# Two-layer trunk: gated linear attention, dilated windowed attention, memory attention

A Trainium2 kernel in Tile, and a series of changes to it. Each change is traced through the code, then its result is given.

The first layer walks 16 blocks of 128 tokens: `ga` normalises and transposes a block, `pre_a` to `pre_d` project it and `gla` carries the state S forward; a second pass (`a2_q`, `a2_gate`, `a2_branch`, `a2_out`) adds memory attention and the gate, stores x1 in DRAM and fills the resident h2T. The second layer runs nine units of windowed attention over three strides, with `gate_unit` and `mem_unit` writing gated branches to DRAM, and the last stage applies the output projection and the final norm. Matmuls issued through `mm3` take F16 or F32R high and low halves (three products), and `load_w` scales the F16 weights by a power of two. SBUF pools are stacked from a left and a right side, and each pool holds bufs slots for every tag, each tile rounded up to 32 bytes a partition, while it is open. Semaphores come from the recorded tile accesses, and a tile of a full tag waits until an earlier tile's last reader has finished.

## The inputs

The reference program's inputs, by name, type and shape:

~~~text
x: float32 [1, 2048, 1024]
mem: float32 [1, 256, 1024]
mem_norm_w: float32 [1024]
norm_w: float32 [2, 1024]
w_memkv: float32 [2, 1024, 512]
w_out: float32 [2, 1024, 1024]
w_in_a: float32 [1, 1024, 2832]
w_gate_up: float32 [1, 16, 384]
b_gate: float32 [1, 384]
gla_norm_w: float32 [1, 192]
w_in_b: float32 [1, 1024, 8192]
final_norm_w: float32 [1024]
~~~

## The kernel

This version passes the check below.

~~~python
import math
from contextlib import ExitStack
import concourse.bass as bass
import concourse.tile as tile
from concourse import mybir
F32 = mybir.dt.float32
F32R = mybir.dt.float32r
F16 = mybir.dt.float16
BF16 = mybir.dt.bfloat16
I32 = mybir.dt.int32
AF = mybir.ActivationFunctionType
ALU = mybir.AluOpType
AX = mybir.AxisListType
P = 128
T = 2048
D = 1024
KT = 8
NB = 16
EPS = 1e-6
HA = 4
DK = 96
DV = 192
NMEM = 256
SQ = 2.0 ** -16
SP = 2.0 ** 14
NEG = -3.0e38
GROUPS = ((1, 16), (4, 4), (16, 1))
SWAP = [(i + 16) % 32 for i in range(32)]
def trunk(ctx, tc, a, out):
    nc = tc.nc
    PE, V, A, G, SY = nc.tensor, nc.vector, nc.scalar, nc.gpsimd, nc.sync
    uid = [0]
    def tl(pool, shape, dt, tag):
        uid[0] += 1
        return pool.tile(shape, dt, name=f"{tag}_{uid[0]}", tag=tag)
    def pool(name, bufs=1, side="left", space=None):
        kw = {"space": space} if space is not None else {"side": side}
        return tc.tile_pool(name=name, bufs=bufs, **kw)
    PS = bass.MemoryType.PSUM
    ps_mm = ctx.enter_context(pool("ps_mm", 2, space=PS))
    ps_tr = ctx.enter_context(pool("ps_tr", 2, space=PS))
    ps_g = ctx.enter_context(pool("ps_g", 2, space=PS))
    ps_o = ctx.enter_context(pool("ps_o", 2, space=PS))
    dram = ctx.enter_context(pool("dram", 1, space=bass.MemoryType.DRAM))
    cp = ctx.enter_context(pool("const", 1))
    sp = ctx.enter_context(pool("small", 4))
    stg = ctx.enter_context(pool("stg", 1))
    def bank(p_):
        return tl(p_, [P, 512], F32, p_.name)
    def cload(name, shape, dt=F32, src=None):
        t = tl(cp, shape, dt, name)
        SY.dma_start(t, a[name] if src is None else src)
        return t
    A.preload_act_table_set("natural_log_exp_and_others")
    ident = cload("ident", [P, P])
    ones = tl(cp, [P, P], F32, "ones")
    G.memset(ones, 1.0)
    eps = tl(cp, [P, 1], F32, "eps")
    G.memset(eps, EPS)
    one1 = tl(cp, [P, 1], F32, "one1")
    G.memset(one1, 1.0)
    def bcast_row(ap, n):
        return bass.AP(tensor=ap.tensor, offset=ap.offset, ap=[[0, P], [1, n]])
    def pow2(dst_s, dst_inv, src, lo, target):
        e = tl(sp, [P, 1], F32, "p2e")
        V.tensor_scalar(out=e, in0=src, scalar1=lo, scalar2=None, op0=ALU.max)
        V.tensor_scalar(out=e.bitcast(I32), in0=e.bitcast(I32), scalar1=0x7F800000,
                        scalar2=None, op0=ALU.bitwise_and)
        V.tensor_scalar(out=dst_inv, in0=e, scalar1=1.0 / target, scalar2=None, op0=ALU.mult)
        V.reciprocal(dst_s, dst_inv)
    def colsum(src):
        t = bank(ps_tr)
        PE.matmul(t[:, 0:1], ones, src, start=True, stop=True)
        return t[:, 0:1]
    def load_w(wt, srcs, n, invh, staging, tag):
        raw = tl(staging, [P, KT, n], F32, tag)
        for c0, ap in srcs:
            m = ap.shape[1]
            v = ap.rearrange("(k p) n -> p k n", p=P)
            for k0 in (0, 4):
                SY.dma_start(raw[:, k0:k0 + 4, c0:c0 + m], v[:, k0:k0 + 4, :])
        rm = tl(sp, [P, 1], F32, "rm")
        V.tensor_reduce(out=rm, in_=raw.rearrange("p k n -> p (k n)"), axis=AX.X,
                        op=ALU.max, apply_absolute_value=True)
        tot = colsum(rm)
        s = tl(sp, [P, 1], F32, "ws")
        inv = tl(cp, [P, 1], F32, f"winv{uid[0]}")
        pow2(s, inv, tot, 2.0 ** -20, 2.0 ** 13)
        A.activation(out=wt[:, 0], in_=raw, func=AF.Copy, scale=s)
        V.scalar_tensor_tensor(out=wt[:, 1], in0=raw, scalar=s, in1=wt[:, 0],
                               op0=ALU.mult, op1=ALU.subtract)
        if invh is not None:
            V.tensor_tensor(out=inv, in0=inv, in1=invh, op=ALU.mult)
        return inv
    def load_w256(ap, invh, wpool, spool=None):
        wt = tl(wpool, [P, 2, KT, 256], F16, "w")
        return wt, load_w(wt, [(0, ap)], 256, invh, spool or stg, "stg")
    def rstd_of(ss, n, dim):
        t = tl(sp, [P, n], F32, f"rs{n}")
        A.activation(out=t, in_=ss, func=AF.Ln, scale=1.0 / dim, bias=eps)
        A.activation(out=t, in_=t, func=AF.Exp, scale=-0.5)
        return t
    def rowss(x, junkp):
        j = tl(junkp, [P, D], BF16, "e")
        ss = tl(sp, [P, 1], F32, "ss")
        A.activation(out=j, in_=x, func=AF.Square, accum_out=ss)
        return ss
    def split_T(src, n, emit):
        for k0 in range(0, n, 4):
            k1 = min(k0 + 4, n)
            t = bank(ps_tr)
            for k in range(k0, k1):
                PE.transpose(t[:, (k - k0) * P:(k - k0 + 1) * P], src[:, k * P:(k + 1) * P], ident)
            emit(k0, k1, t[:, :(k1 - k0) * P])
    def mm3(o, sh, sl, mh, ml, first, last):
        PE.matmul(o, sh, mh, start=first, stop=False)
        PE.matmul(o, sh, ml, start=False, stop=False)
        PE.matmul(o, sl, mh, start=False, stop=last)
    def proj(o, hT, wt, c0, n):
        for k in range(KT):
            mm3(o, hT[:, 0, k, :], hT[:, 1, k, :], wt[:, 0, k, c0:c0 + n], wt[:, 1, k, c0:c0 + n],
                k == 0, k == KT - 1)
    def mem_kv(i, memT, kt_, vm, spools):
        wk = tl(spools[0], [P, KT, 256], F32, "stg")
        SY.dma_start(wk, a["w_memkv"][i, :, 0:256].rearrange("(k p) n -> p k n", p=P))
        wv = tl(spools[1], [P, KT, 256], F32, "stg")
        SY.dma_start(wv, a["w_memkv"][i, :, 256:512].rearrange("(k p) n -> p k n", p=P))
        t = bank(ps_mm)
        for pr in range(2):
            for k in range(KT):
                PE.matmul(t[:, pr * 256:(pr + 1) * 256], wk[:, k, pr * P:(pr + 1) * P], memT[:, k, :],
                          start=k == 0, stop=k == KT - 1)
        V.tensor_copy(kt_.rearrange("p a b -> p (a b)"), t)
        t = bank(ps_mm)
        for m in range(2):
            for k in range(KT):
                PE.matmul(t[:, m * 256:(m + 1) * 256], memT[:, k, m * P:(m + 1) * P], wv[:, k, :],
                          start=k == 0, stop=k == KT - 1)
        V.tensor_copy(vm.rearrange("p a b -> p (a b)"), t)
    def mem_attn(kt_, vm, qm, om, wk, tg):
        qmT = tl(wk, [P, 256], F32, tg[0])
        def emit(k0, k1, t):
            V.tensor_copy(qmT, t)
        split_T(qm, 2, emit)
        den = tl(sp, [P, 4], F32, "mden")
        mx = tl(sp, [P, 4], F32, "mmx")
        ps = []
        for hh in range(2):
            s = bank(ps_g)
            for pr in range(2):
                PE.matmul(s[:, pr * 256:(pr + 1) * 256], qmT[hh * 64:(hh + 1) * 64, pr * P:(pr + 1) * P],
                          kt_[hh * 64:(hh + 1) * 64, pr, :], start=True, stop=True)
            m2 = mx[:, hh * 2:hh * 2 + 2]
            V.tensor_reduce(out=m2, in_=s.rearrange("p (a b) -> p a b", a=2), axis=AX.X, op=ALU.max)
            V.tensor_scalar(out=m2, in0=m2, scalar1=-0.125, scalar2=None, op0=ALU.mult)
            p_ = tl(wk, [P, 512], F32, tg[1 + hh])
            ps.append(p_)
            for pr in range(2):
                j = pr * 2 + hh
                A.activation(out=p_[:, pr * 256:(pr + 1) * 256], in_=s[:, pr * 256:(pr + 1) * 256],
                             func=AF.Exp, scale=0.125, bias=m2[:, pr:pr + 1], accum_out=den[:, j:j + 1])
        o = bank(ps_g)
        for hh in range(2):
            def emit2(k0, k1, t, hh=hh):
                A.activation(out=ps[hh], in_=t, func=AF.Copy)
            split_T(ps[hh], 4, emit2)
            pt = ps[hh]
            for pr in range(2):
                j = pr * 2 + hh
                for m in range(2):
                    PE.matmul(o[:, j * 64:(j + 1) * 64], pt[:, (pr * 2 + m) * P:(pr * 2 + m + 1) * P],
                              vm[:, m, j * 64:(j + 1) * 64], start=m == 0, stop=m == 1)
        V.reciprocal(den, den)
        for j in range(4):
            V.tensor_scalar(out=om[:, j * 64:(j + 1) * 64], in0=o[:, j * 64:(j + 1) * 64],
                            scalar1=den[:, j:j + 1], scalar2=None, op0=ALU.mult)
    def silu(ps, n, inv, neg, dst, wk):
        e = tl(wk, [P, 512], F32, "e")
        for c0 in range(0, n, 512 if len(inv) == 1 else 256):
            j = c0 // 256
            w = min(n, 512) if len(inv) == 1 else 256
            V.tensor_scalar(out=e[:, c0:c0 + w], in0=ps[:, c0:c0 + w], scalar1=neg[j], scalar2=87.0,
                            op0=ALU.mult, op1=ALU.min)
        A.activation(out=e[:, :n], in_=e[:, :n], func=AF.Exp)
        A.activation(out=e[:, :n], in_=e[:, :n], func=AF.Ln, bias=one1)
        A.activation(out=e[:, :n], in_=e[:, :n], func=AF.Exp, scale=-1.0)
        for c0 in range(0, n, 512 if len(inv) == 1 else 256):
            j = c0 // 256
            w = min(n, 512) if len(inv) == 1 else 256
            V.scalar_tensor_tensor(out=dst[:, c0:c0 + w], in0=ps[:, c0:c0 + w], scalar=inv[j],
                                   in1=e[:, c0:c0 + w], op0=ALU.mult, op1=ALU.mult)
    def neg_of(inv):
        t = tl(cp, [P, 1], F32, f"neg{uid[0]}")
        V.tensor_scalar(out=t, in0=inv, scalar1=-1.0, scalar2=None, op0=ALU.mult)
        return t
    x, w_in_a, w_in_b = a["x"], a["w_in_a"], a["w_in_b"]
    hT_d = [tl(dram, [P, 2, KT, P], F16, f"hTd{b}") for b in range(NB)]
    og_d = [tl(dram, [P, 768], F32, f"ogd{b}") for b in range(NB)]
    x1_d = tl(dram, [T, D], F32, "x1d")
    o_d = [[tl(dram, [P, T], F32, f"od{h}_{g}") for g in range(3)] for h in range(6)]
    st_d = [tl(dram, [2, 3, T], F32, f"std{h}") for h in range(6)]
    f_d = [tl(dram, [4, 3, 512], F32, f"fd{h}") for h in range(6)]
    kv_d = tl(dram, [2, P, 512], F32, "kvd")
    br_d = [tl(dram, [P, T], F32, f"brd{k}") for k in range(KT)]
    pa_ctx = ctx.enter_context(ExitStack())
    ca = pa_ctx.enter_context(pool("ca", 1))
    wp = pa_ctx.enter_context(pool("wpa", 5))
    sga = pa_ctx.enter_context(pool("sga", 1))
    KT0 = tl(ca, [P, 2, NMEM], F32, "KT0")
    V0 = tl(ca, [P, 2, 256], F32, "V0")
    def norm_w_scaled(i, p_):
        nwb = tl(p_, [P, D], F32, f"nwb{i}")
        SY.dma_start(nwb, bcast_row(a["norm_w"][i], D))
        m = tl(sp, [P, 1], F32, "rm")
        V.tensor_reduce(out=m, in_=nwb, axis=AX.X, op=ALU.max, apply_absolute_value=True)
        s = tl(sp, [P, 1], F32, "ws")
        inv = tl(cp, [P, 1], F32, f"invh{i}")
        pow2(s, inv, m, 2.0 ** -20, 2.0 ** 9)
        V.tensor_scalar(out=nwb, in0=nwb, scalar1=s, scalar2=None, op0=ALU.mult)
        return nwb, inv
    with ExitStack() as c1:
        k0 = c1.enter_context(pool("k0", 1, "right"))
        w1 = c1.enter_context(pool("w1", 1, "right"))
        s1 = c1.enter_context(pool("s1", 1, "right"))
        k1 = c1.enter_context(pool("k1", 2, "right"))
        k2 = c1.enter_context(pool("k2", 1, "right"))
        def load_x(b):
            xt = tl(k1, [P, D], F32, "x")
            SY.dma_start(xt, x[b * P:(b + 1) * P, :])
            return xt
        xts = {0: load_x(0)}
        nw0, invh0 = norm_w_scaled(0, k0)
        xts[1] = load_x(1)
        def lw1(c0, n, spool):
            wt = tl(w1, [P, 2, KT, n], F16, f"w1_{c0}")
            return wt, load_w(wt, [(0, w_in_a[:, c0:c0 + n])], n, invh0, spool, "stg")
        wv2, iv2 = lw1(1280, 272, s1)
        wv0, iv0 = lw1(768, 256, stg)
        wv1, iv1 = lw1(1024, 256, sga)
        wk1, ik1 = lw1(512, 256, s1)
        wqk, iqk = lw1(256, 256, stg)
        wq0, iq0 = lw1(0, 256, sga)
        iqs = tl(cp, [P, 2], F32, "iqs")
        for j, i_ in ((0, iq0), (1, iqk)):
            V.tensor_scalar(out=iqs[:, j:j + 1], in0=i_, scalar1=DK ** -0.5, scalar2=None, op0=ALU.mult)
        wgu = tl(k0, [17, 384], F32, "wgu")
        SY.dma_start(wgu[0:16, :], a["w_gate_up"])
        SY.dma_start(wgu[16:17, :], a["b_gate"])
        gnw = tl(ca, [P, DV], F32, "gnw")
        SY.dma_start(gnw, bcast_row(a["gla_norm_w"][0], DV))
        tri = tl(k0, [P, P], F32, "tri")
        SY.dma_start(tri, a["tri"])
        rev = tl(k0, [P, P], F32, "rev")
        SY.dma_start(rev, a["rev"])
        ind = tl(k0, [P, 2], F32, "ind")
        SY.dma_start(ind, a["ind"])
        cmask = tl(k0, [P, P], I32, "cmask")
        SY.dma_start(cmask, a["cmask"])
        ATs = []
        for i in range(2):
            t = tl(k0, [P, 512], F32, f"AT{i}")
            G.memset(t, 0.0)
            ATs.append(t)
        S = tl(k1, [DK, HA, DV], F32, "S")
        G.memset(S, 0.0)
        def ga(b):
            xt = xts.pop(b)
            if b + 2 < NB:
                xts[b + 2] = load_x(b + 2)
            r = rstd_of(rowss(xt, k2), 1, D)
            V.scalar_tensor_tensor(out=xt, in0=xt, scalar=r, in1=nw0, op0=ALU.mult, op1=ALU.mult)
            hT = tl(k1, [P, 2, KT, P], F16, "hT")
            def emit(k0, k1_, t):
                hi = hT[:, 0, k0:k1_, :].rearrange("p k n -> p (k n)")
                A.activation(out=hi, in_=t, func=AF.Copy)
                V.tensor_tensor(out=hT[:, 1, k0:k1_, :].rearrange("p k n -> p (k n)"), in0=t, in1=hi,
                                op=ALU.subtract)
            split_T(xt, KT, emit)
            SY.dma_start(hT_d[b], hT)
            return hT
        def pre_a(hT):
            v = tl(k1, [P, 768], F32, "v")
            p0 = bank(ps_mm)
            proj(p0[:, :272], hT, wv2, 0, 272)
            gl = tl(k2, [P, 16], F32, "gl")
            V.tensor_scalar(out=gl, in0=p0[:, 256:272], scalar1=iv2, scalar2=None, op0=ALU.mult)
            A.activation(out=v[:, 512:768], in_=p0[:, :256], func=AF.Copy, scale=iv2)
            t = bank(ps_tr)
            PE.transpose(t[:16, :P], gl, ident)
            glT = tl(k2, [32, P], F32, "glT")
            G.memset(glT, 1.0)
            V.tensor_copy(glT[0:16, :], t[:16, :P])
            z = bank(ps_g)
            PE.matmul(z[:, :384], glT[0:17, :], wgu, start=True, stop=True)
            la = tl(k2, [P, 384], F32, "la")
            A.activation(out=la, in_=z[:, :384], func=AF.Abs)
            A.activation(out=la, in_=la, func=AF.Exp, scale=-1.0)
            A.activation(out=la, in_=la, func=AF.Ln, bias=one1)
            V.scalar_tensor_tensor(out=la, in0=z[:, :384], scalar=0.0, in1=la, op0=ALU.min,
                                   op1=ALU.subtract)
            bb = bank(ps_g)
            PE.matmul(bb[:, :384], tri, la, start=True, stop=True)
            eb = tl(k1, [P, 384], F32, "eb")
            enb = tl(k1, [P, 384], F32, "enb")
            elb = tl(k1, [P, 384], F32, "elb")
            A.activation(out=enb, in_=bb[:, :384], func=AF.Exp, scale=-1.0)
            A.activation(out=eb, in_=bb[:, :384], func=AF.Exp)
            br = bank(ps_g)
            PE.matmul(br[:, :384], rev, la, start=True, stop=True)
            A.activation(out=elb, in_=br[:, :384], func=AF.Exp)
            dc = bank(ps_g)
            for h in range(HA):
                PE.matmul(dc[:DK, 2 * h:2 * h + 2], la[:, h * DK:(h + 1) * DK], ind, start=True, stop=True)
            dec = tl(k1, [DK, 8], F32, "dec")
            A.activation(out=dec, in_=dc[:DK, 0:8], func=AF.Exp)
            return hT, (v, eb, enb, elb, dec)
        def pre_b(hT, r):
            v = r[0]
            p1 = bank(ps_mm)
            proj(p1[:, 0:256], hT, wv0, 0, 256)
            A.activation(out=v[:, 0:256], in_=p1[:, 0:256], func=AF.Copy, scale=iv0)
            proj(p1[:, 256:512], hT, wv1, 0, 256)
            A.activation(out=v[:, 256:512], in_=p1[:, 256:512], func=AF.Copy, scale=iv1)
        def scaled(dst, ps, inv):
            V.scalar_tensor_tensor(out=dst, in0=ps, scalar=inv, in1=dst, op0=ALU.mult, op1=ALU.mult)
        def pre_c(hT, r):
            v, eb, enb, elb, dec = r
            p2 = bank(ps_mm)
            proj(p2[:, 0:256], hT, wk1, 0, 256)
            scaled(enb[:, 128:384], p2[:, 0:256], ik1)
            scaled(elb[:, 128:384], p2[:, 0:256], ik1)
        def pre_d(hT, r):
            v, eb, enb, elb, dec = r
            p3 = bank(ps_mm)
            proj(p3[:, 256:512], hT, wqk, 0, 256)
            scaled(enb[:, 0:128], p3[:, 384:512], iqk)
            scaled(elb[:, 0:128], p3[:, 384:512], iqk)
            scaled(eb[:, 256:384], p3[:, 256:384], iqs[:, 1:2])
            proj(p3[:, 0:256], hT, wq0, 0, 256)
            scaled(eb[:, 0:256], p3[:, 0:256], iqs[:, 0:1])
        def gla(b, r, S):
            v, eb, enb, elb, dec = r
            qT = tl(k1, [DK, 512], F32, "qT")
            kT = tl(k1, [DK, 512], F32, "kT")
            for src, dst, on_act in ((enb, kT, True), (eb, qT, False)):
                t = bank(ps_tr)
                for h in range(HA):
                    PE.transpose(t[:DK, h * P:(h + 1) * P], src[:, h * DK:(h + 1) * DK], ident)
                if on_act:
                    A.activation(out=dst, in_=t[:DK, :], func=AF.Copy)
                else:
                    V.tensor_copy(dst, t[:DK, :])
            am = bank(ps_g)
            for h in range(HA):
                PE.matmul(am[:, h * P:(h + 1) * P], kT[:, h * P:(h + 1) * P], qT[:, h * P:(h + 1) * P],
                          start=True, stop=True)
            AT = ATs[b % 2]
            V.copy_predicated(AT.rearrange("p (h i) -> p h i", h=HA),
                              cmask.unsqueeze(1).to_broadcast([P, HA, P]),
                              am.rearrange("p (h i) -> p h i", h=HA))
            Ss = [S]
            for c in range(2):
                Sn = tl(k1, [DK, HA, DV], F32, "S")
                for hp in range(2):
                    t = bank(ps_g)
                    for hh in range(2):
                        h = hp * 2 + hh
                        PE.matmul(t[:DK, hh * DV:(hh + 1) * DV], elb[c * 64:(c + 1) * 64, h * DK:(h + 1) * DK],
                                  v[c * 64:(c + 1) * 64, h * DV:(h + 1) * DV], start=True, stop=True)
                    for hh in range(2):
                        h = hp * 2 + hh
                        V.scalar_tensor_tensor(out=Sn[:, h, :], in0=Ss[-1][:, h, :],
                                               scalar=dec[:, 2 * h + c:2 * h + c + 1],
                                               in1=t[:DK, hh * DV:(hh + 1) * DV], op0=ALU.mult, op1=ALU.add)
                Ss.append(Sn)
                if c == 0:
                    ob = [bank(ps_o), bank(ps_o)]
                    for h in range(HA):
                        o = ob[h // 2][:, (h % 2) * DV:(h % 2 + 1) * DV]
                        PE.matmul(o, AT[:, h * P:(h + 1) * P], v[:, h * DV:(h + 1) * DV], start=True, stop=False)
                        for cc in range(2):
                            PE.matmul(o[cc * 64:(cc + 1) * 64, :],
                                      qT[:, h * P + cc * 64:h * P + (cc + 1) * 64], Ss[cc][:, h, :],
                                      start=False, stop=True)
            ss = tl(sp, [P, 4], F32, "ss4")
            oj = tl(k2, [P, DV], BF16, "oj")
            for h in range(HA):
                A.activation(out=oj, in_=ob[h // 2][:, (h % 2) * DV:(h % 2 + 1) * DV], func=AF.Square,
                             accum_out=ss[:, h:h + 1])
            r4 = rstd_of(ss, 4, DV)
            og = tl(k1, [P, 768], F32, "og")
            for h in range(HA):
                V.scalar_tensor_tensor(out=og[:, h * DV:(h + 1) * DV],
                                       in0=ob[h // 2][:, (h % 2) * DV:(h % 2 + 1) * DV],
                                       scalar=r4[:, h:h + 1], in1=gnw, op0=ALU.mult, op1=ALU.mult)
            SY.dma_start(og_d[b], og)
            return Ss[-1]
        pres = {}
        hs = [ga(0), ga(1)]
        for b in range(2):
            pres[b] = pre_a(hs[b])
        for f in (pre_b, pre_c, pre_d):
            for b in range(2):
                f(*pres[b])
        w2 = []
        wo = []
        for b in range(NB):
            hT = ga(b + 2) if b + 2 < NB else None
            S = gla(b, pres.pop(b)[1], S)
            if hT is not None:
                pres[b + 2] = pre_a(hT)
                for f in (pre_b, pre_c, pre_d):
                    f(*pres[b + 2])
            if b == 1:
                memT = tl(s1, [P, KT, NMEM], F32, "stg")
                mnw = tl(k2, [P, D], F32, "mnw")
                SY.dma_start(mnw, bcast_row(a["mem_norm_w"], D))
                mts = tl(sga, [P, 2, D], F32, "stg")
                for m in range(2):
                    mt = mts[:, m, :]
                    SY.dma_start(mt, a["mem"][m * P:(m + 1) * P, :])
                    r = rstd_of(rowss(mt, k2), 1, D)
                    V.scalar_tensor_tensor(out=mt, in0=mt, scalar=r, in1=mnw, op0=ALU.mult, op1=ALU.mult)
                    def emit(k0_, k1_, t, m=m):
                        V.tensor_copy(memT[:, k0_:k1_, m * P:(m + 1) * P], t.rearrange("p (k n) -> p k n", n=P))
                    split_T(mt, KT, emit)
                mem_kv(0, memT, KT0, V0, (stg, sga))
                tk = tl(k2, [P, 2, 256], F32, "e")
                tv = tl(k2, [P, 2, 256], F32, "e2")
                mem_kv(1, memT, tk, tv, (stg, sga))
                SY.dma_start(kv_d[0], tk.rearrange("p a b -> p (a b)"))
                SY.dma_start(kv_d[1], tv.rearrange("p a b -> p (a b)"))
            if 2 <= b < 7:
                c0 = 1552 if b == 2 else 1808 + (b - 3) * 256
                w2.append(load_w256(w_in_a[:, c0:c0 + 256], invh0, wp, stg if b % 2 else sga))
    ch = ctx.enter_context(ExitStack())
    h2p = ch.enter_context(pool("h2p", 1, "right"))
    h2T = tl(h2p, [P, 2, KT, T], F16, "h2T")
    with ExitStack() as c2:
        wo_p = c2.enter_context(pool("wo", 1, "right"))
        k1 = c2.enter_context(pool("a2k1", 2, "right"))
        k2 = c2.enter_context(pool("a2k2", 1, "right"))
        for j in range(4):
            wt = tl(wo_p, [P, 2, KT, 256], F16, f"wo{j}")
            wo.append((wt, load_w(wt, [(0, a["w_out"][0, :, j * 256:(j + 1) * 256])], 256, None,
                                  (stg, sga)[j % 2], "stg")))
        nw1, invh1 = norm_w_scaled(1, ca)
        wqm, iqm = w2[0]
        gneg = [neg_of(i) for _, i in w2[1:]]
        iwo = tl(cp, [P, 4], F32, "iwo")
        for j in range(4):
            V.tensor_copy(iwo[:, j:j + 1], wo[j][1])
        bmix = tl(cp, [P, 1], F32, "bmix")
        rm = tl(sp, [P, 1], F32, "rm")
        V.tensor_reduce(out=rm, in_=V0.rearrange("p a b -> p (a b)"), axis=AX.X, op=ALU.max,
                        apply_absolute_value=True)
        tot = colsum(rm)
        V.tensor_reduce(out=bmix, in_=gnw, axis=AX.X, op=ALU.max, apply_absolute_value=True)
        V.tensor_scalar(out=bmix, in0=bmix, scalar1=14.0, scalar2=None, op0=ALU.mult)
        V.tensor_tensor(out=bmix, in0=tot, in1=bmix, op=ALU.max)
        def a2_q(b):
            hT = tl(k1, [P, 2, KT, P], F16, "hT")
            SY.dma_start(hT, hT_d[b])
            pq = bank(ps_mm)
            proj(pq[:, :256], hT, wqm, 0, 256)
            qm = tl(k2, [P, 256], F32, "qm")
            A.activation(out=qm, in_=pq[:, :256], func=AF.Copy, scale=iqm)
            om = tl(k1, [P, 256], F32, "om")
            mem_attn(KT0, V0, qm, om, k2, ("qmT", "mp", "mpt"))
            return hT, om
        def a2_gate(hT):
            sg = tl(k1, [P, D], F32, "sg")
            for gh in range(2):
                pg = bank(ps_mm)
                for j in range(2):
                    proj(pg[:, j * 256:(j + 1) * 256], hT, w2[1 + gh * 2 + j][0], 0, 256)
                silu(pg, 512, [w2[1 + gh * 2 + j][1] for j in range(2)],
                     gneg[gh * 2:gh * 2 + 2], sg[:, gh * 512:(gh + 1) * 512], k2)
            gm = tl(sp, [P, 1], F32, "gm")
            V.tensor_reduce(out=gm, in_=sg, axis=AX.X, op=ALU.max, apply_absolute_value=True)
            V.tensor_tensor(out=gm, in0=gm, in1=bmix, op=ALU.mult)
            st = tl(sp, [P, 1], F32, "stok")
            it = tl(sp, [P, 1], F32, "itok")
            pow2(st, it, gm, 2.0 ** -40, 2.0 ** 14)
            cj = tl(sp, [P, 4], F32, "cj")
            V.tensor_scalar(out=cj, in0=iwo, scalar1=it, scalar2=None, op0=ALU.mult)
            return sg, st, cj
        def a2_branch(b, om, sg, st):
            og = tl(k2, [P, 768], F32, "og")
            SY.dma_start(og, og_d[b])
            V.scalar_tensor_tensor(out=sg[:, 0:768], in0=og, scalar=st, in1=sg[:, 0:768], op0=ALU.mult,
                                   op1=ALU.mult)
            V.scalar_tensor_tensor(out=sg[:, 768:1024], in0=om, scalar=st, in1=sg[:, 768:1024], op0=ALU.mult,
                                   op1=ALU.mult)
            bT = tl(k2, [P, 2, KT, P], F16, "bT")
            def emit(k0, k1_, t):
                hi = bT[:, 0, k0:k1_, :].rearrange("p k n -> p (k n)")
                A.activation(out=hi, in_=t, func=AF.Copy)
                V.tensor_tensor(out=bT[:, 1, k0:k1_, :].rearrange("p k n -> p (k n)"), in0=t, in1=hi,
                                op=ALU.subtract)
            split_T(sg, KT, emit)
            return bT
        def a2_out(b, bT, cj):
            xt = tl(k1, [P, D], F32, "x")
            SY.dma_start(xt, x[b * P:(b + 1) * P, :])
            for gh in range(2):
                po = bank(ps_o)
                for j in range(2):
                    jj = gh * 2 + j
                    proj(po[:, j * 256:(j + 1) * 256], bT, wo[jj][0], 0, 256)
                    V.scalar_tensor_tensor(out=xt[:, jj * 256:(jj + 1) * 256], in0=po[:, j * 256:(j + 1) * 256],
                                           scalar=cj[:, jj:jj + 1], in1=xt[:, jj * 256:(jj + 1) * 256],
                                           op0=ALU.mult, op1=ALU.add)
            SY.dma_start(x1_d[b * P:(b + 1) * P, :], xt)
            r = rstd_of(rowss(xt, k2), 1, D)
            V.scalar_tensor_tensor(out=xt, in0=xt, scalar=r, in1=nw1, op0=ALU.mult, op1=ALU.mult)
            def emit(k0, k1_, t):
                tv = t.rearrange("p (k n) -> p k n", n=P)
                hi = h2T[:, 0, k0:k1_, b * P:(b + 1) * P]
                A.activation(out=hi, in_=tv, func=AF.Copy)
                V.tensor_tensor(out=h2T[:, 1, k0:k1_, b * P:(b + 1) * P], in0=tv, in1=hi, op=ALU.subtract)
            split_T(xt, KT, emit)
        hT, om = a2_q(0)
        gt = a2_gate(hT)
        for b in range(NB):
            bT = a2_branch(b, om, gt[0], gt[1])
            cj = gt[2]
            if b + 1 < NB:
                hT, om = a2_q(b + 1)
            a2_out(b, bT, cj)
            if b + 1 < NB:
                gt = a2_gate(hT)
    pa_ctx.close()
    def vblk(t, g, j):
        nph, nb = GROUPS[g]
        return t.rearrange("p (l f) -> p f l", f=nph)[:, j // nb, (j % nb) * P:(j % nb + 1) * P]
    def perm(t, g):
        return t if g == 0 else t.rearrange("p (l f) -> p f l", f=GROUPS[g][0])
    def gdst(t, g, c):
        if g == 0:
            return t[:, c * 512:(c + 1) * 512]
        f = GROUPS[g][0]
        n = 512 // f
        return t.rearrange("p (f l) -> p f l", f=f)[:, :, c * n:(c + 1) * n]
    cb = ctx.enter_context(pool("cb", 1))
    masks = {}
    for nm, n in (("mw", 256), ("mf", P)):
        masks[nm] = tl(cb, [P, n], F32, nm)
        SY.dma_start(masks[nm], a[nm])
    rope = tl(cb, [P, T // 2], F32, "rope")
    SY.dma_start(rope, a["rope"])
    c3 = ctx.enter_context(ExitStack())
    gk = c3.enter_context(pool("gk", 1))
    bk = c3.enter_context(pool("bk", 2))
    wp = c3.enter_context(pool("wpb", 4))
    c4 = c3.enter_context(ExitStack())
    vp = c4.enter_context(pool("vp", 2))
    qp = c4.enter_context(pool("qp", 2))
    fsc = {}
    def wbase(u):
        return u[1] * 2304 + u[0] * 256
    def load_qk(u):
        base = wbase(u)
        wq, iq = load_w256(w_in_b[:, base:base + 256], invh1, wp)
        wk, ik = load_w256(w_in_b[:, base + 768:base + 1024], invh1, wp)
        sc = tl(cp, [P, 1], F32, f"sc{u}")
        V.tensor_scalar(out=sc, in0=iq, scalar1=ik, scalar2=(128.0 ** -0.5) / (SQ * SQ), op0=ALU.mult,
                        op1=ALU.mult)
        return wq, wk, sc, neg_of(sc)
    def load_v(u):
        base = wbase(u)
        wv, iv = load_w256(w_in_b[:, base + 1536:base + 1792], invh1, wp)
        f = tl(cp, [P, 1], F32, f"fsc{u}")
        V.tensor_scalar(out=f, in0=iv, scalar1=1.0 / (SQ * SP), scalar2=None, op0=ALU.mult)
        fsc[u] = f
        return wv
    def proj_v(u, wv):
        g = u[1]
        vts = []
        for half in range(2):
            vt = tl(vp, [P, 2, 8, 256], F16, "v")
            vts.append(vt)
            for j2 in range(4):
                t = bank(ps_mm)
                for jj in range(2):
                    j = half * 8 + j2 * 2 + jj
                    o = t[:, jj * 256:(jj + 1) * 256]
                    for k in range(KT):
                        mm3(o, vblk(h2T[:, 0, k, :], g, j), vblk(h2T[:, 1, k, :], g, j),
                            wv[:, 0, k, :], wv[:, 1, k, :], k == 0, k == KT - 1)
                hi = vt[:, 0, j2 * 2:j2 * 2 + 2, :].rearrange("p a b -> p (a b)")
                A.activation(out=hi, in_=t, func=AF.Copy, scale=SQ)
                V.scalar_tensor_tensor(out=vt[:, 1, j2 * 2:j2 * 2 + 2, :].rearrange("p a b -> p (a b)"),
                                       in0=t, scalar=SQ, in1=hi, op0=ALU.mult, op1=ALU.subtract)
        return vts
    def proj_qk(u, i, w_):
        g = u[1]
        qk = []
        for w, nm in ((w_[0], "q"), (w_[1], "k")):
            dst = tl(qp, [P, 2, T], F16, nm)
            qk.append(dst)
            for c in range(4):
                cs = slice(c * 512, (c + 1) * 512)
                t = bank(ps_mm)
                for k in range(KT):
                    mm3(t, w[:, 0, k, i * P:(i + 1) * P], w[:, 1, k, i * P:(i + 1) * P],
                        h2T[:, 0, k, cs], h2T[:, 1, k, cs], k == 0, k == KT - 1)
                sh = tl(bk, [P, 512], F32, "sh")
                r0 = 64 * (c // 2)
                rc = rope[r0:r0 + 32, (c % 2) * 512:(c % 2 + 1) * 512]
                rs = rope[r0 + 32:r0 + 64, (c % 2) * 512:(c % 2 + 1) * 512]
                sw = sh[r0 + 32:r0 + 64, :]
                V.stream_shuffle(sw, t[0:32, :], SWAP)
                G.tensor_tensor(out=sw, in0=sw, in1=rs, op=ALU.mult)
                V.tensor_tensor(out=t[0:32, :], in0=t[0:32, :], in1=rc, op=ALU.mult)
                V.tensor_tensor(out=t[0:32, :], in0=t[0:32, :], in1=sw, op=ALU.add)
                hi = gdst(dst[:, 0, :], g, c)
                A.activation(out=hi, in_=perm(t, g), func=AF.Copy, scale=SQ)
                V.scalar_tensor_tensor(out=gdst(dst[:, 1, :], g, c), in0=perm(t, g), scalar=SQ, in1=hi,
                                       op0=ALU.mult, op1=ALU.subtract)
        return qk
    def attend(u, i, qk, vts, w_):
        hp, g = u
        sc, nsc = w_[2], w_[3]
        nph, nb = GROUPS[g]
        h = hp * 2 + i
        q, k_ = qk
        st = tl(sp, [P, 32], F32, "st")
        for j4 in range(4):
            ob = bank(ps_o)
            for j2 in range(2):
                js = [j4 * 4 + j2 * 2, j4 * 4 + j2 * 2 + 1]
                s = bank(ps_g)
                mx = tl(sp, [P, 2], F32, "mx")
                pm = tl(bk, [P, 512], F32, "pm")
                ws = []
                for jj, j in enumerate(js):
                    w = 2 if j % nb > 0 else 1
                    ws.append(w)
                    o = s[:, jj * 256:jj * 256 + w * P]
                    qs = slice(j * P, (j + 1) * P)
                    ks = slice((j + 1 - w) * P, (j + 1) * P)
                    mm3(o, q[:, 0, qs], q[:, 1, qs], k_[:, 0, ks], k_[:, 1, ks], True, True)
                    V.tensor_tensor_reduce(out=pm[:, jj * 256:jj * 256 + w * P], in0=o,
                                           in1=masks["mw" if w == 2 else "mf"], scale=1.0,
                                           scalar=NEG, op0=ALU.add, op1=ALU.max,
                                           accum_out=mx[:, jj:jj + 1])
                V.tensor_scalar(out=st[:, js[0]:js[0] + 2], in0=mx, scalar1=nsc, scalar2=None, op0=ALU.mult)
                pt = bank(ps_tr)
                slot = 0
                slots = []
                for jj, j in enumerate(js):
                    w = ws[jj]
                    p_ = pm[:, jj * 256:jj * 256 + w * P]
                    A.activation(out=p_, in_=p_, func=AF.Exp, scale=sc, bias=st[:, j:j + 1],
                                 accum_out=st[:, 16 + j:17 + j])
                    for hf in range(w):
                        PE.transpose(pt[:, slot * P:(slot + 1) * P], p_[:, hf * P:(hf + 1) * P], ident)
                        slots.append((jj, hf, slot))
                        slot += 1
                ptf = tl(bk, [P, 2, 512], F16, "pt")
                n = slot * P
                A.activation(out=ptf[:, 0, :n], in_=pt[:, :n], func=AF.Copy, scale=SP)
                V.scalar_tensor_tensor(out=ptf[:, 1, :n], in0=pt[:, :n], scalar=SP, in1=ptf[:, 0, :n],
                                       op0=ALU.mult, op1=ALU.subtract)
                for jj, hf, sl in slots:
                    j = js[jj]
                    kb = j - ws[jj] + 1 + hf
                    vt = vts[kb // 8]
                    vh = vt[:, 0, kb % 8, i * P:(i + 1) * P]
                    vl = vt[:, 1, kb % 8, i * P:(i + 1) * P]
                    o = ob[:, (j % 4) * P:(j % 4 + 1) * P]
                    mm3(o, vh, vl, ptf[:, 0, sl * P:(sl + 1) * P], ptf[:, 1, sl * P:(sl + 1) * P],
                        hf == 0, hf == ws[jj] - 1)
            osb = tl(gk, [P, 512], F32, "osb")
            V.tensor_copy(osb, ob)
            SY.dma_start(o_d[h][g][:, j4 * 512:(j4 + 1) * 512], osb)
        t = bank(ps_tr)
        PE.transpose(t[:32, :P], st, ident)
        stT = tl(gk, [32, P], F32, "stT")
        n = 16 // nph
        V.tensor_copy(stT.rearrange("p (r l) -> p r l", r=n), t[:32, :P].rearrange("p (l r) -> p r l", r=n))
        for s_ in range(2):
            rows = stT[s_ * 16:(s_ + 1) * 16, :].rearrange("p (r l) -> p r l", r=n)
            dv = st_d[h][s_, g, :].rearrange("(r f b l) -> f b r l", r=n, f=nph, b=nb)
            for p_ in range(nph if g == 1 else 1):
                if g == 0:
                    SY.dma_start(dv[0], rows)
                elif g == 1:
                    SY.dma_start(dv[p_], rows[p_ * 4:(p_ + 1) * 4])
                else:
                    SY.dma_start(st_d[h][s_, g, :].rearrange("(q l) -> q l", q=16),
                                 stT[s_ * 16:(s_ + 1) * 16, :])
    def gate_unit(hp, w_):
        wg, ig = w_
        ng = neg_of(ig)
        nm = tl(gk, [32, 3, P], F32, "nm")
        dn = tl(gk, [32, 3, P], F32, "dn")
        for i in range(2):
            for s_, t in ((0, nm), (1, dn)):
                SY.dma_start(t[i * 16:(i + 1) * 16], st_d[hp * 2 + i][s_].rearrange("g (q l) -> q g l", q=16))
        mn = tl(gk, [32, P], F32, "mn")
        V.tensor_tensor(out=mn, in0=nm[:, 0, :], in1=nm[:, 1, :], op=ALU.min)
        V.tensor_tensor(out=mn, in0=mn, in1=nm[:, 2, :], op=ALU.min)
        for g in range(3):
            V.tensor_tensor(out=nm[:, g, :], in0=mn, in1=nm[:, g, :], op=ALU.subtract)
        A.activation(out=nm, in_=nm, func=AF.Exp)
        V.tensor_tensor(out=dn, in0=dn, in1=nm, op=ALU.mult)
        V.tensor_tensor(out=mn, in0=dn[:, 0, :], in1=dn[:, 1, :], op=ALU.add)
        V.tensor_tensor(out=mn, in0=mn, in1=dn[:, 2, :], op=ALU.add)
        V.reciprocal(mn, mn)
        for g in range(3):
            V.scalar_tensor_tensor(out=nm[:, g, :], in0=nm[:, g, :], scalar=fsc[hp, g][0:32, :], in1=mn,
                                   op0=ALU.mult, op1=ALU.mult)
        for i in range(2):
            fv = f_d[hp * 2 + i].rearrange("c g (q l) -> g q c l", q=16)
            for g in range(3):
                SY.dma_start(fv[g], nm[i * 16:(i + 1) * 16, g, :].rearrange("q (c l) -> q c l", c=4))
        for c in range(4):
            for i in range(2):
                h = hp * 2 + i
                cs = slice(c * 512, (c + 1) * 512)
                t = bank(ps_mm)
                for k in range(KT):
                    mm3(t, wg[:, 0, k, i * P:(i + 1) * P], wg[:, 1, k, i * P:(i + 1) * P],
                        h2T[:, 0, k, cs], h2T[:, 1, k, cs], k == 0, k == KT - 1)
                sg = tl(bk, [P, 512], F32, "sg")
                silu(t, 512, [ig], [ng], sg, gk)
                fb = tl(gk, [P, 3, 16, 32], F32, "fb")
                src = f_d[h][c, 0, :]
                SY.dma_start(fb.rearrange("p g q l -> p (g q l)"),
                             bass.AP(tensor=src.tensor, offset=src.offset, ap=[[0, P], [1, 1536]]))
                og = tl(bk, [P, 3, 512], F32, "og")
                SY.dma_start(og[:, 0, :], o_d[h][0][:, cs])
                SY.dma_start(og[:, 1, :].rearrange("p (f l) -> p f l", f=4), gdst(o_d[h][1], 1, c))
                SY.dma_start(og[:, 2, :].rearrange("p (f l) -> p f l", f=16), gdst(o_d[h][2], 2, c))
                G.tensor_tensor(out=fb[:, 2], in0=og[:, 2, :].rearrange("p (q l) -> p q l", q=16),
                                in1=fb[:, 2], op=ALU.mult)
                V.tensor_tensor(out=fb[:, 0], in0=og[:, 0, :].rearrange("p (l q) -> p q l", q=16),
                                in1=fb[:, 0], op=ALU.mult)
                f1v = fb[:, 1].rearrange("p (r f) l -> p r f l", f=4)
                V.tensor_tensor(out=f1v, in0=og[:, 1, :].rearrange("p (f l r) -> p r f l", f=4, r=4),
                                in1=f1v, op=ALU.mult)
                acc = fb[:, 0]
                V.tensor_tensor(out=acc, in0=acc, in1=fb[:, 1], op=ALU.add)
                V.tensor_tensor(out=acc, in0=acc, in1=fb[:, 2], op=ALU.add)
                sv = sg.rearrange("p (l q) -> p q l", q=16)
                V.tensor_tensor(out=sv, in0=acc, in1=sv, op=ALU.mult)
                SY.dma_start(br_d[h][:, cs], sg)
    def mem_unit(mc, mk):
        KT1 = tl(mc, [P, 2, NMEM], F32, "KT1")
        SY.dma_start(KT1.rearrange("p a b -> p (a b)"), kv_d[0])
        V1 = tl(mc, [P, 2, 256], F32, "V1")
        SY.dma_start(V1.rearrange("p a b -> p (a b)"), kv_d[1])
        wg, ig = load_w256(w_in_b[:, 7936:8192], invh1, wp)
        ng = neg_of(ig)
        wm, im = load_w256(w_in_b[:, 6912:7168], invh1, wp)
        for c in range(4):
            cs = slice(c * 512, (c + 1) * 512)
            onats = [tl(bk, [P, 2, 256], F32, "pm") for _ in range(2)]
            for p_ in range(4):
                u = slice(c * 512 + p_ * P, c * 512 + (p_ + 1) * P)
                t = bank(ps_mm)
                for k in range(KT):
                    mm3(t[:, :256], h2T[:, 0, k, u], h2T[:, 1, k, u], wm[:, 0, k, :], wm[:, 1, k, :],
                        k == 0, k == KT - 1)
                qm = tl(mk, [P, 256], F32, "qm")
                A.activation(out=qm, in_=t[:, :256], func=AF.Copy, scale=im)
                mem_attn(KT1, V1, qm, onats[p_ // 2][:, p_ % 2, :], mk, ("qmT", "mp", "mpt"))
            for pr in range(2):
                t = bank(ps_mm)
                for k in range(KT):
                    mm3(t, wg[:, 0, k, pr * P:(pr + 1) * P], wg[:, 1, k, pr * P:(pr + 1) * P],
                        h2T[:, 0, k, cs], h2T[:, 1, k, cs], k == 0, k == KT - 1)
                sg = tl(bk, [P, 512], F32, "sg")
                silu(t, 512, [ig], [ng], sg, gk)
                t2 = bank(ps_tr)
                for p_ in range(4):
                    PE.transpose(t2[:, p_ * P:(p_ + 1) * P], onats[p_ // 2][:, p_ % 2, pr * P:(pr + 1) * P], ident)
                V.tensor_tensor(out=sg, in0=t2, in1=sg, op=ALU.mult)
                SY.dma_start(br_d[6 + pr][:, cs], sg)
    units = [(hp, g) for hp in range(3) for g in range(3)]
    wv = load_v(units[0])
    wqk = load_qk(units[0])
    vts = proj_v(units[0], wv)
    qk = proj_qk(units[0], 0, wqk)
    for n, u in enumerate(units):
        last = n == len(units) - 1
        attend(u, 0, qk, vts, wqk)
        qk = proj_qk(u, 1, wqk)
        wold = wqk
        if not last:
            if u[1] == 0 and u[0] > 0:
                gate_w = load_w256(w_in_b[:, 7168 + (u[0] - 1) * 256:7424 + (u[0] - 1) * 256], invh1, wp)
            wqk = load_qk(units[n + 1])
            wv = load_v(units[n + 1])
        attend(u, 1, qk, vts, wold)
        if not last:
            if u[1] == 0 and u[0] > 0:
                gate_unit(u[0] - 1, gate_w)
            qk = proj_qk(units[n + 1], 0, wqk)
            vts = proj_v(units[n + 1], wv)
    c4.close()
    wr = c3.enter_context(pool("wr", 1))
    wh, wl = [], []
    def load_wo(j, p_):
        raw = tl(stg, [P, KT, 256], F32, "stg")
        SY.dma_start(raw, a["w_out"][1, :, j * 256:(j + 1) * 256].rearrange("(k p) n -> p k n", p=P))
        hi = tl(p_, [P, KT, 256], F32R, f"wh{j}")
        lo = tl(p_, [P, KT, 256], F32R, f"wl{j}")
        A.activation(out=hi, in_=raw, func=AF.Copy)
        V.tensor_tensor(out=lo, in0=raw, in1=hi.bitcast(F32), op=ALU.subtract)
        wh.append(hi)
        wl.append(lo)
    cm = c3.enter_context(ExitStack())
    mem_unit(cm.enter_context(pool("mc", 1)), cm.enter_context(pool("mk", 2)))
    for j in range(2):
        load_wo(j, wr)
    gate_unit(2, load_w256(w_in_b[:, 7680:7936], invh1, wp))
    cm.close()
    ch.close()
    with ExitStack() as c5:
        f0 = c5.enter_context(pool("f0", 1, "right"))
        f1 = c5.enter_context(pool("f1", 2, "right"))
        load_wo(2, f0)
        load_wo(3, f0)
        fw = tl(f0, [P, D], F32, "fw")
        SY.dma_start(fw, bcast_row(a["final_norm_w"], D))
        x1v = x1_d.rearrange("(b p) d -> b p d", p=P)
        ov = out.rearrange("(b p) d -> b p d", p=P)
        for p_ in range(NB):
            u = slice(p_ * P, (p_ + 1) * P)
            br = tl(f1, [P, KT, P], F32, "br")
            for k in range(KT):
                SY.dma_start(br[:, k, :], br_d[k][:, u])
            xt = tl(f1, [P, D], F32, "x1")
            SY.dma_start(xt, x1v[p_])
            bh = tl(f1, [P, KT, P], F32R, "bh")
            bl = tl(f1, [P, KT, P], F32R, "bl")
            A.activation(out=bh, in_=br, func=AF.Copy)
            V.tensor_tensor(out=bl, in0=br, in1=bh.bitcast(F32), op=ALU.subtract)
            for hf in range(2):
                t = bank(ps_mm)
                cs = slice(hf * 512, (hf + 1) * 512)
                for j in range(2):
                    jj = hf * 2 + j
                    for k in range(KT):
                        mm3(t[:, j * 256:(j + 1) * 256], bh[:, k, :], bl[:, k, :], wh[jj][:, k, :],
                            wl[jj][:, k, :], k == 0, k == KT - 1)
                V.tensor_tensor(out=xt[:, cs], in0=t, in1=xt[:, cs], op=ALU.add)
            r = rstd_of(rowss(xt, f1), 1, D)
            V.scalar_tensor_tensor(out=xt, in0=xt, scalar=r, in1=fw, op0=ALU.mult, op1=ALU.mult)
            SY.dma_start(ov[p_], xt)
def _constants():
    import numpy as np
    f = np.float32
    c = {}
    c["ident"] = np.eye(P, dtype=f)
    i = np.arange(P)
    same = (i[:, None] // 64) == (i[None, :] // 64)
    c["tri"] = (same & (i[:, None] <= i[None, :])).astype(f) / f(16)
    c["rev"] = (same & (i[:, None] > i[None, :])).astype(f) / f(16)
    c["ind"] = ((i[:, None] // 64) == np.arange(2)[None, :]).astype(f) / f(16)
    c["cmask"] = (same & (i[:, None] <= i[None, :])).astype(np.int32)
    half = 16
    inv = f(500000.0) ** (-np.arange(half, dtype=f) / f(half))
    tok = np.arange(T)
    ang = tok.astype(f)[None, :] * inv[:, None]
    co, si = np.cos(ang), np.sin(ang)
    tab = np.concatenate([co, co, -si, si], axis=0)
    c["rope"] = np.concatenate([tab[:, :T // 2], tab[:, T // 2:]], axis=0).astype(f)
    def mask(qt, kt):
        d = qt[:, None] - kt[None, :]
        return np.where((d >= 0) & (d <= P), f(0), f(NEG)).astype(f)
    c["mf"] = mask(i, i)
    c["mw"] = mask(i + P, np.arange(256))
    return c
_INS = {
    "x": (T, D), "mem": (NMEM, D), "mem_norm_w": (D,), "norm_w": (2, D), "w_memkv": (2, D, 512),
    "w_out": (2, D, D), "w_in_a": (D, 2832), "w_gate_up": (16, 384), "b_gate": (1, 384),
    "gla_norm_w": (1, DV), "w_in_b": (D, 8192), "final_norm_w": (D,),
}
def kernel(**inputs):
    import numpy as np
    import concourse.bacc as bacc
    from concourse.bass_utils import run_bass_kernel_spmd
    nc = bacc.Bacc("TRN2", target_bir_lowering=False, num_devices=1)
    arrays, aps = {}, {}
    data = {n: np.ascontiguousarray(np.asarray(inputs[n])).reshape(s) for n, s in _INS.items()}
    data.update(_constants())
    for n, v in data.items():
        arrays[f"in_{n}"] = v
        aps[n] = nc.dram_tensor(f"in_{n}", v.shape, mybir.dt.from_np(v.dtype), kind="ExternalInput").ap()
    out = nc.dram_tensor("out_0", (T, D), F32, kind="ExternalOutput").ap()
    with tile.TileContext(nc) as tc, ExitStack() as ctx:
        trunk(ctx, tc, aps, out)
    r = run_bass_kernel_spmd(nc, [arrays], core_ids=[0])
    return r.results[0]["out_0"].reshape(1, T, D)
~~~

## The check

Each version is built for the chip and then run in the instruction-level simulator with its race detector on. The run must end, and the outputs must be finite and agree with the reference within bounds. A version can fail by a data race (a PSUM bank conflict among them), a semaphore race, a deadlock, NaN or inf, wrong values, a read of memory that it has not written, or a refusal by the build. The simulator fills memory that was never written with NaN and refuses most reads of bytes that still belong to an earlier tile. Tile gives a tile its slot at its first write; tiles of one tag take their slots in the order in which the code first writes them, while other ready work may be reordered; a deadlock over slots is found when the kernel is built.

## Change 1, to the kernel above

~~~diff
--- before.py
+++ after.py
@@ -812,12 +812,10 @@
         V.tensor_tensor(out=lo, in0=raw, in1=hi.bitcast(F32), op=ALU.subtract)
         wh.append(hi)
         wl.append(lo)
-    cm = c3.enter_context(ExitStack())
-    mem_unit(cm.enter_context(pool("mc", 1)), cm.enter_context(pool("mk", 2)))
+    mem_unit(c3.enter_context(pool("mc", 1)), c3.enter_context(pool("mk", 2)))
     for j in range(2):
         load_wo(j, wr)
     gate_unit(2, load_w256(w_in_b[:, 7680:7936], invh1, wp))
-    cm.close()
     ch.close()
     with ExitStack() as c5:
         f0 = c5.enter_context(pool("f0", 1, "right"))
~~~

The pools mc and mk are now entered on c3 directly, so they stay open through the final c5 stage instead of closing before ch. Two things are to be checked: whether f0 and f1 fit in SBUF beside mc, mk, wr and the other pools of c3 once h2p is gone, and whether ch can close h2p while mc and mk are still open.

In the c5 stage the right side opens f0 and f1. f0 holds wh2, wl2, wh3 and wl3 at 8 KiB each plus fw at 4 KiB: 36 KiB. f1 has bufs 2 over br, x1, bh and bl at 4 KiB each and the BF16 junk "e" of `rowss(xt, f1)` at 2 KiB: 36 KiB. On the left stay const 3.78, small 2.25, stg 8, cb 5.5, gk 14, bk 28, wpb 32 and wr 32 KiB. With `c3.enter_context(pool("mc", 1))` and `c3.enter_context(pool("mk", 2))`, mc (4) and mk (two buffers of 6, so 12) stay too, making 141.53 KiB.

The Trainium skill's page "SBUF — State Buffer" leaves 208 KiB for tiles. With h2p gone, f0 brings the sum to 177.53, so at most 30.47 KiB are left. f1 needs 36 and cannot be placed.

mc and mk are on the left, h2p alone on the right. `ch.close()` therefore releases the top of its own side and needs nothing from mc or mk. That place holds; the room for f1 decides.

Verdict: the build refuses it.

Result: the version was refused by the build.

~~~text
ValueError: Not enough space for pool "f1" with 36 kb per partition, max_allocated=0 in MemoryType.SB. There was 30.3125 kb per partition left
  Pool allocated at kernel.py:822
  line 893, in kernel: with tile.TileContext(nc) as tc, ExitStack() as ctx:
~~~

## Change 2, to the kernel above

~~~diff
--- before.py
+++ after.py
@@ -55,9 +55,14 @@
     ident = cload("ident", [P, P])
     ones = tl(cp, [P, P], F32, "ones")
     G.memset(ones, 1.0)
-    eps = tl(cp, [P, 1], F32, "eps")
+    cols = tl(cp, [P, 160], F32, "cols")
+    ncol = [0]
+    def col(n=1):
+        ncol[0] += n
+        return cols[:, ncol[0] - n:ncol[0]]
+    eps = col()
     G.memset(eps, EPS)
-    one1 = tl(cp, [P, 1], F32, "one1")
+    one1 = col()
     G.memset(one1, 1.0)
     def bcast_row(ap, n):
         return bass.AP(tensor=ap.tensor, offset=ap.offset, ap=[[0, P], [1, n]])
@@ -79,16 +84,26 @@
             v = ap.rearrange("(k p) n -> p k n", p=P)
             for k0 in (0, 4):
                 SY.dma_start(raw[:, k0:k0 + 4, c0:c0 + m], v[:, k0:k0 + 4, :])
-        rm = tl(sp, [P, 1], F32, "rm")
-        V.tensor_reduce(out=rm, in_=raw.rearrange("p k n -> p (k n)"), axis=AX.X,
-                        op=ALU.max, apply_absolute_value=True)
-        tot = colsum(rm)
+        rm = tl(sp, [P, 2], F32, "rm")
+        for i in range(2):
+            hv = raw[:, 4 * i:4 * i + 4, :]
+            A.activation(out=wt[:, 1, 4 * i:4 * i + 4, :].bitcast(BF16), in_=hv, func=AF.Square,
+                         accum_out=rm[:, i:i + 1])
+        tot = bank(ps_tr)[:, 0:1]
+        for i in range(2):
+            PE.matmul(tot, ones, rm[:, i:i + 1], start=i == 0, stop=i == 1)
+        nrm = tl(sp, [P, 1], F32, "nrm")
+        V.tensor_scalar(out=nrm, in0=tot, scalar1=2.0 ** -40, scalar2=None, op0=ALU.max)
+        A.activation(out=nrm, in_=nrm, func=AF.Ln)
+        A.activation(out=nrm, in_=nrm, func=AF.Exp, scale=0.5)
         s = tl(sp, [P, 1], F32, "ws")
-        inv = tl(cp, [P, 1], F32, f"winv{uid[0]}")
-        pow2(s, inv, tot, 2.0 ** -20, 2.0 ** 13)
-        A.activation(out=wt[:, 0], in_=raw, func=AF.Copy, scale=s)
-        V.scalar_tensor_tensor(out=wt[:, 1], in0=raw, scalar=s, in1=wt[:, 0],
-                               op0=ALU.mult, op1=ALU.subtract)
+        inv = col()
+        pow2(s, inv, nrm, 2.0 ** -20, 2.0 ** 13)
+        for i in range(2):
+            ks = slice(4 * i, 4 * i + 4)
+            A.activation(out=wt[:, 0, ks], in_=raw[:, ks], func=AF.Copy, scale=s)
+            V.scalar_tensor_tensor(out=wt[:, 1, ks], in0=raw[:, ks], scalar=s, in1=wt[:, 0, ks],
+                                   op0=ALU.mult, op1=ALU.subtract)
         if invh is not None:
             V.tensor_tensor(out=inv, in0=inv, in1=invh, op=ALU.mult)
         return inv
@@ -563,7 +578,7 @@
         base = wbase(u)
         wq, iq = load_w256(w_in_b[:, base:base + 256], invh1, wp)
         wk, ik = load_w256(w_in_b[:, base + 768:base + 1024], invh1, wp)
-        sc = tl(cp, [P, 1], F32, f"sc{u}")
+        sc = col()
         V.tensor_scalar(out=sc, in0=iq, scalar1=ik, scalar2=(128.0 ** -0.5) / (SQ * SQ), op0=ALU.mult,
                         op1=ALU.mult)
         return wq, wk, sc, neg_of(sc)
~~~

Several one-column constants move into slices of one cols tile, and load_w scales by a root of summed squares, computed in halves, instead of summed row maxima. Two things are to be checked: whether the scale from nrm keeps wt[:, 0] and wt[:, 1] finite and accurate in F16, and whether the Square output in wt[:, 1] is wholly overwritten before any matmul reads it.

`AF.Square` with `accum_out=rm[:, i:i + 1]` sums squares over four of the eight k-slices per pass. The two matmuls with ones (`start=i == 0, stop=i == 1`) add both columns over 128 partitions, so tot is the block's full sum of squares, and Ln then Exp with `scale=0.5` give its root. No element exceeds nrm. `pow2` keeps the exponent, e ≤ nrm < 2e, and s = 2^13/e, so scaled weights stay under 2^14, inside F16. Over 2^18 entries the root-mean-square element scales to about 16 to 32, leaving residuals far above F16's 2^-24 step.

The Square output fills `wt[:, 1]` as BF16, whose exponent range is fp32's. s depends on both sums, so neither `scalar_tensor_tensor` can precede a Square, and the slices 0:4 and 4:8 rewrite all eight k-slices. Matmuls read wt after those writes.

Room also holds: cols adds 640 bytes and nrm 4 × 32, while 47 winv tiles, 9 sc tiles, eps and one1 drop 58 × 32 = 1856. Of 160 columns, 58 are taken.

Verdict: it passes the check.

Result: the version passed the check.

## Change 3, to the kernel above

~~~diff
--- before.py
+++ after.py
@@ -55,9 +55,14 @@
     ident = cload("ident", [P, P])
     ones = tl(cp, [P, P], F32, "ones")
     G.memset(ones, 1.0)
-    eps = tl(cp, [P, 1], F32, "eps")
+    cols = tl(cp, [P, 160], F32, "cols")
+    ncol = [0]
+    def col(n=1):
+        ncol[0] += n
+        return cols[:, ncol[0] - n:ncol[0]]
+    eps = col()
     G.memset(eps, EPS)
-    one1 = tl(cp, [P, 1], F32, "one1")
+    one1 = col()
     G.memset(one1, 1.0)
     def bcast_row(ap, n):
         return bass.AP(tensor=ap.tensor, offset=ap.offset, ap=[[0, P], [1, n]])
~~~

The constants eps and one1 become one-column slices of a new 160-column cols tile in the const pool, filled by the same memsets. Two things are to be checked: whether the const pool with cols still leaves room in SBUF for every later set of open pools, and whether each activation that takes eps or one1 as bias reads only a column its memset has written.

The const pool stays open for the whole kernel and reserves every tag it ever holds. ident and ones take 512 bytes a partition each, and `cols = tl(cp, [P, 160], F32, "cols")` takes 640. The 87 remaining small tiles (47 winv, 17 neg, 2 invh, iqs, iwo, bmix, 9 sc, 9 fsc) are padded to 32 bytes each, 2784. The pool is 4448 bytes; cols added 640 and only eps and one1, 64 bytes, went away.

In the second pass the left side also holds small 2304, stg 8192, ca 8960, wpa 40960 and sga 8192, 73056 with const. The right side holds h2p 65536, wo 32768 and a2k1 26624. Of the 212992 bytes (208 KiB) that the Trainium skill's page "SBUF — State Buffer" leaves, at most 15008 remain. a2k2 needs qm, qmT, mp, mpt, e, og and bT: 1024 + 1024 + 3 × 2048 + 3072 + 4096 = 15360 bytes. It cannot be placed.

The biases are sound: `G.memset(eps, EPS)` and `G.memset(one1, 1.0)` write columns 0 and 1, the only ones read.

Verdict: the build refuses it.

Result: the version was refused by the build.

~~~text
ValueError: Not enough space for pool "a2k2" with 15 kb per partition, max_allocated=0 in MemoryType.SB. There was 14.5 kb per partition left
  Pool allocated at kernel.py:447
  line 900, in kernel: with tile.TileContext(nc) as tc, ExitStack() as ctx:
~~~

## Change 4, on top of change 2

~~~diff
--- before.py
+++ after.py
@@ -205,7 +205,7 @@
             V.scalar_tensor_tensor(out=dst[:, c0:c0 + w], in0=ps[:, c0:c0 + w], scalar=inv[j],
                                    in1=e[:, c0:c0 + w], op0=ALU.mult, op1=ALU.mult)
     def neg_of(inv):
-        t = tl(cp, [P, 1], F32, f"neg{uid[0]}")
+        t = col()
         V.tensor_scalar(out=t, in0=inv, scalar1=-1.0, scalar2=None, op0=ALU.mult)
         return t
     x, w_in_a, w_in_b = a["x"], a["w_in_a"], a["w_in_b"]
@@ -229,7 +229,7 @@
         m = tl(sp, [P, 1], F32, "rm")
         V.tensor_reduce(out=m, in_=nwb, axis=AX.X, op=ALU.max, apply_absolute_value=True)
         s = tl(sp, [P, 1], F32, "ws")
-        inv = tl(cp, [P, 1], F32, f"invh{i}")
+        inv = col()
         pow2(s, inv, m, 2.0 ** -20, 2.0 ** 9)
         V.tensor_scalar(out=nwb, in0=nwb, scalar1=s, scalar2=None, op0=ALU.mult)
         return nwb, inv
@@ -255,7 +255,7 @@
         wk1, ik1 = lw1(512, 256, s1)
         wqk, iqk = lw1(256, 256, stg)
         wq0, iq0 = lw1(0, 256, sga)
-        iqs = tl(cp, [P, 2], F32, "iqs")
+        iqs = col(2)
         for j, i_ in ((0, iq0), (1, iqk)):
             V.tensor_scalar(out=iqs[:, j:j + 1], in0=i_, scalar1=DK ** -0.5, scalar2=None, op0=ALU.mult)
         wgu = tl(k0, [17, 384], F32, "wgu")
@@ -462,10 +462,10 @@
         nw1, invh1 = norm_w_scaled(1, ca)
         wqm, iqm = w2[0]
         gneg = [neg_of(i) for _, i in w2[1:]]
-        iwo = tl(cp, [P, 4], F32, "iwo")
+        iwo = col(4)
         for j in range(4):
             V.tensor_copy(iwo[:, j:j + 1], wo[j][1])
-        bmix = tl(cp, [P, 1], F32, "bmix")
+        bmix = col()
         rm = tl(sp, [P, 1], F32, "rm")
         V.tensor_reduce(out=rm, in_=V0.rearrange("p a b -> p (a b)"), axis=AX.X, op=ALU.max,
                         apply_absolute_value=True)
@@ -542,9 +542,8 @@
             cj = gt[2]
             if b + 1 < NB:
                 hT, om = a2_q(b + 1)
+                gt = a2_gate(hT)
             a2_out(b, bT, cj)
-            if b + 1 < NB:
-                gt = a2_gate(hT)
     pa_ctx.close()
     def vblk(t, g, j):
         nph, nb = GROUPS[g]
@@ -585,7 +584,7 @@
     def load_v(u):
         base = wbase(u)
         wv, iv = load_w256(w_in_b[:, base + 1536:base + 1792], invh1, wp)
-        f = tl(cp, [P, 1], F32, f"fsc{u}")
+        f = col()
         V.tensor_scalar(out=f, in0=iv, scalar1=1.0 / (SQ * SP), scalar2=None, op0=ALU.mult)
         fsc[u] = f
         return wv
@@ -907,7 +906,7 @@
         arrays[f"in_{n}"] = v
         aps[n] = nc.dram_tensor(f"in_{n}", v.shape, mybir.dt.from_np(v.dtype), kind="ExternalInput").ap()
     out = nc.dram_tensor("out_0", (T, D), F32, kind="ExternalOutput").ap()
-    with tile.TileContext(nc) as tc, ExitStack() as ctx:
+    with tile.TileContext(nc, schedule_with_timeline_sim=True) as tc, ExitStack() as ctx:
         trunk(ctx, tc, aps, out)
     r = run_bass_kernel_spmd(nc, [arrays], core_ids=[0])
     return r.results[0]["out_0"].reshape(1, T, D)
~~~

More small constants become cols slices, a2_gate for the next block now precedes a2_out, and TileContext is given schedule_with_timeline_sim=True. Two things are to be checked: whether the tags sg, hT, e and the PSUM banks still get slots without deadlock under the new order and scheduler, and whether all col() requests stay within 160 columns, each written before it is read.

`a2_branch` finishes with sg of block b in `split_T(sg, KT, emit)` before `gt = a2_gate(hT)` writes the next one, so the 2 slots of sg suffice. hT of block b is last read in its own `a2_gate`, before `a2_q(b + 1)` loads another into the second slot. e has one slot: both `silu` calls of block b + 1 come first, then `rowss` in `a2_out(b, bT, cj)`. `silu` depends on pg, built from hT and w2, and on nothing in `a2_out(b)`, so e is released. pg uses ps_mm and po uses ps_o, two banks each.

A tag's slots are handed out in code order whichever ready instruction the scheduler prefers, so ready work never competes for a slot, and `schedule_with_timeline_sim=True` cannot make a circle the code lacks.

The columns are eps, one1, 47 inv, 9 sc, 17 neg, 2 invh, 2 iqs, 4 iwo, bmix and 9 f: 93 of 160. Each is written by a memset, `pow2`, `tensor_scalar`, `tensor_copy` or `tensor_reduce` ahead of its readers; both iqs and all four iwo columns are filled by their loops.

Verdict: it passes the check.

Result: the version passed the check.

## Change 5, to the kernel above

~~~diff
--- before.py
+++ after.py
@@ -55,9 +55,14 @@
     ident = cload("ident", [P, P])
     ones = tl(cp, [P, P], F32, "ones")
     G.memset(ones, 1.0)
-    eps = tl(cp, [P, 1], F32, "eps")
+    cols = tl(cp, [P, 160], F32, "cols")
+    ncol = [0]
+    def col(n=1):
+        ncol[0] += n
+        return cols[:, ncol[0] - n:ncol[0]]
+    eps = col()
     G.memset(eps, EPS)
-    one1 = tl(cp, [P, 1], F32, "one1")
+    one1 = col()
     G.memset(one1, 1.0)
     def bcast_row(ap, n):
         return bass.AP(tensor=ap.tensor, offset=ap.offset, ap=[[0, P], [1, n]])
@@ -190,7 +195,7 @@
             V.scalar_tensor_tensor(out=dst[:, c0:c0 + w], in0=ps[:, c0:c0 + w], scalar=inv[j],
                                    in1=e[:, c0:c0 + w], op0=ALU.mult, op1=ALU.mult)
     def neg_of(inv):
-        t = tl(cp, [P, 1], F32, f"neg{uid[0]}")
+        t = col()
         V.tensor_scalar(out=t, in0=inv, scalar1=-1.0, scalar2=None, op0=ALU.mult)
         return t
     x, w_in_a, w_in_b = a["x"], a["w_in_a"], a["w_in_b"]
@@ -214,7 +219,7 @@
         m = tl(sp, [P, 1], F32, "rm")
         V.tensor_reduce(out=m, in_=nwb, axis=AX.X, op=ALU.max, apply_absolute_value=True)
         s = tl(sp, [P, 1], F32, "ws")
-        inv = tl(cp, [P, 1], F32, f"invh{i}")
+        inv = col()
         pow2(s, inv, m, 2.0 ** -20, 2.0 ** 9)
         V.tensor_scalar(out=nwb, in0=nwb, scalar1=s, scalar2=None, op0=ALU.mult)
         return nwb, inv
@@ -240,7 +245,7 @@
         wk1, ik1 = lw1(512, 256, s1)
         wqk, iqk = lw1(256, 256, stg)
         wq0, iq0 = lw1(0, 256, sga)
-        iqs = tl(cp, [P, 2], F32, "iqs")
+        iqs = col(2)
         for j, i_ in ((0, iq0), (1, iqk)):
             V.tensor_scalar(out=iqs[:, j:j + 1], in0=i_, scalar1=DK ** -0.5, scalar2=None, op0=ALU.mult)
         wgu = tl(k0, [17, 384], F32, "wgu")
@@ -447,10 +452,10 @@
         nw1, invh1 = norm_w_scaled(1, ca)
         wqm, iqm = w2[0]
         gneg = [neg_of(i) for _, i in w2[1:]]
-        iwo = tl(cp, [P, 4], F32, "iwo")
+        iwo = col(4)
         for j in range(4):
             V.tensor_copy(iwo[:, j:j + 1], wo[j][1])
-        bmix = tl(cp, [P, 1], F32, "bmix")
+        bmix = col()
         rm = tl(sp, [P, 1], F32, "rm")
         V.tensor_reduce(out=rm, in_=V0.rearrange("p a b -> p (a b)"), axis=AX.X, op=ALU.max,
                         apply_absolute_value=True)
@@ -527,9 +532,8 @@
             cj = gt[2]
             if b + 1 < NB:
                 hT, om = a2_q(b + 1)
+                gt = a2_gate(hT)
             a2_out(b, bT, cj)
-            if b + 1 < NB:
-                gt = a2_gate(hT)
     pa_ctx.close()
     def vblk(t, g, j):
         nph, nb = GROUPS[g]
@@ -563,14 +567,14 @@
         base = wbase(u)
         wq, iq = load_w256(w_in_b[:, base:base + 256], invh1, wp)
         wk, ik = load_w256(w_in_b[:, base + 768:base + 1024], invh1, wp)
-        sc = tl(cp, [P, 1], F32, f"sc{u}")
+        sc = col()
         V.tensor_scalar(out=sc, in0=iq, scalar1=ik, scalar2=(128.0 ** -0.5) / (SQ * SQ), op0=ALU.mult,
                         op1=ALU.mult)
         return wq, wk, sc, neg_of(sc)
     def load_v(u):
         base = wbase(u)
         wv, iv = load_w256(w_in_b[:, base + 1536:base + 1792], invh1, wp)
-        f = tl(cp, [P, 1], F32, f"fsc{u}")
+        f = col()
         V.tensor_scalar(out=f, in0=iv, scalar1=1.0 / (SQ * SP), scalar2=None, op0=ALU.mult)
         fsc[u] = f
         return wv
@@ -892,7 +896,7 @@
         arrays[f"in_{n}"] = v
         aps[n] = nc.dram_tensor(f"in_{n}", v.shape, mybir.dt.from_np(v.dtype), kind="ExternalInput").ap()
     out = nc.dram_tensor("out_0", (T, D), F32, kind="ExternalOutput").ap()
-    with tile.TileContext(nc) as tc, ExitStack() as ctx:
+    with tile.TileContext(nc, schedule_with_timeline_sim=True) as tc, ExitStack() as ctx:
         trunk(ctx, tc, aps, out)
     r = run_bass_kernel_spmd(nc, [arrays], core_ids=[0])
     return r.results[0]["out_0"].reshape(1, T, D)
~~~

Small constants other than the winv tiles become cols slices, the next a2_gate moves ahead of a2_out, and schedule_with_timeline_sim=True is set. Two things are to be checked: whether the build under that scheduler finds a slot for every tile, among them sg, e and those of load_w, without deadlock, and whether a2_out(b) still uses block b's cj and bT after gt is rebound.

In room, cols adds 640 bytes and replaces 42 tiles of 32 bytes (17 neg, 9 sc, 9 fsc, 2 invh, eps, one1, iqs, iwo, bmix), 1344 bytes, so every pool still fits; 46 of 160 columns are used. sg has 2 slots and block b's is finished in `a2_branch` before `a2_gate` writes the next. The one slot of e goes to both `silu` calls of block b + 1, which need nothing from `a2_out(b)`, then to its `rowss`. In `load_w`, raw is last read by that call's own `scalar_tensor_tensor`, and the wo tiles have separate tags. Slots of a tag follow code order, so the scheduler's choice among ready work cannot add a circle.

`cj = gt[2]` binds block b's tile before `gt = a2_gate(hT)` rebinds gt, and `a2_out(b, bT, cj)` receives that object. Tag cj has 4 slots in small, so the next block's cj takes another while block b's waits for its readers. bT has one slot, written only in `a2_branch`; the next `a2_branch` follows `a2_out(b)`, so its bytes stay valid.

Verdict: it passes the check.

Result: the version passed the check.
